# A change to a kernel

A Trainium2 kernel in raw Bass. Each change is traced through the code before it is run; then its result is given, and at the end why.

## The inputs

From the reference program:

~~~python
D_MODEL = 1024
BATCH = 1
SEQ = 4096
DEPTH = 1
DEC_BATCH = 1
DEC_SEQ = 64
PAST_LEN = 4096
CHUNK = 64
RET_HEADS = 4
RET_DK = D_MODEL // 8
RET_DV = D_MODEL // 8
RET_WIDTH = RET_HEADS * RET_DV
ATT_HEAD_DIM = 64
ATT_Q_HEADS = (D_MODEL // 2) // ATT_HEAD_DIM
ATT_KV_HEADS = 2
ATT_GROUP = ATT_Q_HEADS // ATT_KV_HEADS
ATT_WIDTH = ATT_Q_HEADS * ATT_HEAD_DIM
WINDOW = 128
MIX_WIDTH = RET_WIDTH + ATT_WIDTH
IN_WIDTH = (2 * RET_HEADS * RET_DK + RET_HEADS * RET_DV + RET_WIDTH
            + ATT_WIDTH + 2 * ATT_KV_HEADS * ATT_HEAD_DIM + ATT_WIDTH)
ROPE_BASE = 10000.0
NORM_EPS = 1e-6
GN_EPS = 1e-5
kernel_name = "hymba_retention_swa_sink_stream_step"
_drawn_inputs = setup_inputs
def setup_inputs(seed: int = 0) -> dict:
    key = jax.random.key(seed)
    ks = jax.random.split(key, 16)
    f = jnp.float32
    D = D_MODEL
    x_prompt = jax.random.normal(ks[0], (BATCH, SEQ, D), f)
    x_sample = jax.random.normal(ks[1], (DEC_BATCH, DEC_SEQ, D), f)
    c_prompt = jax.random.normal(ks[2], (BATCH, D), f)
    c_sample = jax.random.normal(ks[3], (DEC_BATCH, D), f)
    state_ret = 0.5 * jax.random.normal(ks[4], (DEPTH, DEC_BATCH, RET_HEADS, RET_DK, RET_DV), f)
    cache_k = jax.random.normal(ks[5], (DEPTH, DEC_BATCH, WINDOW, ATT_KV_HEADS, ATT_HEAD_DIM), f)
    cache_v = jax.random.normal(ks[6], (DEPTH, DEC_BATCH, WINDOW, ATT_KV_HEADS, ATT_HEAD_DIM), f)
    norm_g = 1.0 + 0.02 * jax.random.normal(ks[7], (DEPTH, D), f)
    w_ada = 0.5 * jax.random.normal(ks[8], (DEPTH, D, 3 * D), f) * D ** -0.5
    b_ada = 0.01 * jax.random.normal(ks[9], (DEPTH, 3 * D), f)
    w_in = jax.random.normal(ks[10], (DEPTH, D, IN_WIDTH), f) * D ** -0.5
    sink = 0.5 * jax.random.normal(ks[11], (DEPTH, ATT_Q_HEADS), f)
    w_out = jax.random.normal(ks[12], (DEPTH, MIX_WIDTH, D), f) * MIX_WIDTH ** -0.5
    final_g = 1.0 + 0.02 * jax.random.normal(ks[13], (D,), f)
    return {"x_prompt": x_prompt, "x_sample": x_sample, "c_prompt": c_prompt, "c_sample": c_sample,
            "state_ret": state_ret, "cache_k": cache_k, "cache_v": cache_v,
            "norm_g": norm_g, "w_ada": w_ada, "b_ada": b_ada, "w_in": w_in, "sink": sink,
            "w_out": w_out, "final_g": final_g}
def setup_inputs(seed=0):
    import zlib
    import numpy as np
    out = dict(_drawn_inputs(seed))
    spreads = {}
    factors = {'sink': 38.765, 'final_g': 7.524}
    for name, (base, spread) in spreads.items():
        noise = np.random.default_rng([zlib.crc32(name.encode()), seed]).standard_normal(out[name].shape)
        drawn = base * np.exp(spread * noise) if base else spread * noise
        out[name] = __import__('jax').numpy.asarray(drawn.astype(out[name].dtype))
    for name, factor in factors.items():
        out[name] = (out[name] * factor).astype(out[name].dtype)
    return out
~~~

## The kernel

This version passes the check below. Parts that the changes do not touch are left out, as marked.

~~~python
from contextlib import ExitStack
import concourse.bass as bass
from concourse import mybir
F32 = mybir.dt.float32
F32R = mybir.dt.float32r
ALU = mybir.AluOpType
ACT = mybir.ActivationFunctionType
P = 128
D = 1024
KC = D // P
SEQ = 4096
NT = SEQ // P
SAMPLE = NT
HALF = P // 2
COLS = 512
RH = 4
DK = 128
HD = 64
QH = 8
IN_W = 3328
OFF_RQ, OFF_RK, OFF_RV, OFF_RG, OFF_AQ, OFF_KV, OFF_AG = 0, 512, 1024, 1536, 2048, 2560, 2816
KV = 256
# ... lines 23 to 25 left out
SCORE_SCALE = HD ** -0.5
MASKED = -1e30
def build_program(nc, x_prompt, x_sample, c_prompt, c_sample, state_ret, cache_k, cache_v, norm_g, w_ada,
# ... lines 29 to 32 left out
    with ctx:
        def sb(name, shape, dt=F32, where=ctx):
            return where.enter_context(nc.sbuf_tensor(name, shape, dt))
        def sem(name):
            return ctx.enter_context(nc.semaphore(name))
# ... lines 38 to 43 left out
        ident = sb("ident", [P, P])
# ... lines 45 to 53 left out
        zero = small[:, 25:26]
# ... lines 55 to 86 left out
        h_scale = tiny_a[:, 108:124].rearrange("p (k c) -> p k c", c=2)
        h_shift = tiny_a[:, 124:140].rearrange("p (k c) -> p k c", c=2)
        mod_rows = s_t
        bias_rows = sb("bias_rows", [P, COLS], F32, phase_a)
# ... lines 91 to 111 stand in the diff
        mask = sb("mask", [P, 2, 2 * P])
        kv_cache = sb("kv_cache", [P, 3 * P])
        tiny_b = sb("tiny_b", [P, 64])
        neg_sink = tiny_b[:, 0:8]
        s_max = tiny_b[:, 8:16]
        s_bias = tiny_b[:, 16:24]
# ... lines 118 to 121 left out
        rden = tiny_b[:, 56:64]
# ... lines 123 to 125 left out
        bank = [ctx.enter_context(nc.psum_tensor(f"bank{i}", [P, COLS], F32)) for i in range(8)]
        za0, za1, xb0, xb1, qs_b, ky_b, out_b, upd_b = bank
        zb0, zb1, zb2, s0_b, s1_b, t0_b, t1_b, pv_b = bank
        c_loaded, mod_loaded, tab_loaded, state_loaded = (sem(n) for n in ("c_loaded", "mod_loaded", "tab_loaded", "state_loaded"))
        stage_loaded = [sem(f"stage{n}_loaded") for n in range(4)]
# ... lines 131 to 133 left out
        w_hi_done, w_lo_done, gate_rows, gate_stored, b_rows_loaded = (
            sem(n) for n in ("w_hi_done", "w_lo_done", "gate_rows", "gate_stored", "b_rows_loaded"))
        x_loaded, rope_loaded, h_stored, yr_stored = (sem(n) for n in ("x_loaded", "rope_loaded", "h_stored", "yr_stored"))
        ssq_done, rstd_mean, rstd_done, xn_done, x_transposed, h_done, hi_done, lo_done = (
            sem(n) for n in ("ssq_done", "rstd_mean", "rstd_done", "xn_done", "x_transposed", "h_done", "hi_done", "lo_done"))
        za_ready = sem("za_ready")
        zq_read, q_done, q_transposed, qt_done, zk_read, k_done, k_transposed, kt_done = (
            sem(n) for n in ("zq_read", "q_done", "q_transposed", "qt_done", "zk_read", "k_done", "k_transposed", "kt_done"))
        q_mul, k_mul = sem("q_mul"), sem("k_mul")
        vdec_done, v_done, rg_tanh, rg_done, s_ready, st_done, out_ready, upd_ready, state_done = (
            sem(n) for n in ("vdec_done", "v_done", "rg_tanh", "rg_done", "s_ready", "st_done", "out_ready",
                             "upd_ready", "state_done"))
        gn_stat_done, gn_mv_done, gn_var_done, gn_rstd_done, gn_done, yr_done, yr_transposed, yrt_done = (
            sem(n) for n in ("gn_stat_done", "gn_mv_done", "gn_var_done", "gn_rstd_done", "gn_done", "yr_done",
                             "yr_transposed", "yrt_done"))
        state_out = sem("state_out")
        fixed_loaded, hb_loaded, yr_loaded, cache_loaded, newer_loaded, kv_out = (
            sem(n) for n in ("fixed_loaded", "hb_loaded", "yr_loaded", "cache_loaded", "newer_loaded", "kv_out"))
# ... lines 152 to 165 stand in the diff
        fsq0_done, fsq_done, fsum_done, fmean_done, frstd_done, fin_done = (
            sem(n) for n in ("fsq0_done", "fsq_done", "fsum_done", "fmean_done", "frstd_done", "fin_done"))
        block = ctx.enter_context(nc.Block())
        def wait(eng, s, value):
            if not (isinstance(value, int) and value <= 0):
                eng.wait_ge(s, value)
        def heads(ap, n=RH):
# ... lines 173 to 178 stand in the diff
                   for g, off in enumerate((OFF_RQ, OFF_RK, OFF_RV, OFF_RG)) for s in range(2)]
        pieces += [("gate", w_ada_k[:, 2 * s:2 * s + 2, 2 * D:3 * D]) for s in range(4)]
        N_EARLY = len(pieces)
# ... lines 182 to 194 stand in the diff
        ada_no = {n: i for i, n in enumerate(n for n, p in enumerate(pieces) if p[0] in ("ada", "gate"))}
        def stage_view(n):
            ap = stages[slot_of[n]]
            if pieces[n][0] == "ada":
                return ap
            width = {"w": COLS, "gate": D, "kv": KV}[pieces[n][0]]
            return ap.rearrange("p (k n) -> p k n", n=width)
        def wait_piece_used(eng, n):
            if n in split_no:
                eng.wait_ge(w_lo_done, split_no[n] + 1)
            else:
                eng.wait_ge(ada_used, ada_no[n] + 1)
        def load_piece(eng, n):
# ... lines 208 to 214 stand in the diff
            if pieces[n][0] == "kv":
                return (wkvl if low else wkvh)[:, :, :]
            g, k = pieces[n][2:]
            return (wl if low else wh)[:, g, k:k + 4, :]
        def free_of_phase_a(eng, n):
            if n > N_EARLY:
                eng.wait_ge(za_ready, 4 * SAMPLE + pieces[n][2] + 1)
        def split_hi(act, n):
            arrived(act, n)
            free_of_phase_a(act, n)
            nc.scalar.activation(part_of(n, False), stage_view(n), ACT.Copy).then_inc(w_hi_done, 1)
        def split_lo(dve, n):
            dve.wait_ge(w_hi_done, split_no[n] + 1)
            nc.vector.tensor_tensor(part_of(n, True), stage_view(n), part_of(n, False).bitcast(F32),
                                    ALU.subtract).then_inc(w_lo_done, 1)
        FIRST_W, FIRST_GATE = KC, KC + 8
        def phase_tiles(eng, slot, last):
            slot(0, 0)
            slot(0, 1)
            with eng.Fori(1, NT // 2 - 1) as i:
                slot(i, 0)
                slot(i, 1)
            for t in range(NT - 2, last + 1):
                slot(t // 2, t % 2)
        def key_rows(rows, e):
            return rows[:, 0:2 * P].rearrange("p (g e d) -> p g e d", g=2, e=2)[:, :, e, :]
        def cached(rows, half, newer):
            at = slice(HALF * half, HALF * (half + 1))
# ... lines 243 to 248 stand in the diff
        def _(sp):
            for c, src in enumerate((c_prompt, c_sample)):
                sp.dma_start(c_in[:, c, :], src.rearrange("b (p k) -> (b p) k", k=KC)).then_inc(c_loaded, 16)
            sp.dma_start(ident[:, :], ident_tab).then_inc(c_loaded, 16)
# ... lines 253 to 255 left out
            with nc.allow_non_contiguous_dma(reason="a few short columns"):
                sp.dma_start(g_col, norm_g.rearrange("a (k p) -> (a p) k", p=P)).then_inc(mod_loaded, 16)
                sp.dma_start(b_col, b_ada[:, 0:2 * D].rearrange("a (k p) -> (a p) k", p=P)).then_inc(mod_loaded, 16)
# ... lines 259 to 262 left out
            sp.dma_start(qdec[:, :], qdec_tab.partition_broadcast(P)).then_inc(tab_loaded, 16)
# ... lines 264 to 273 left out
            def slot(i, u):
# ... lines 275 to 304 left out
                if static(i) and t == SAMPLE:
                    sp.wait_ge(state_done, NT)
                    sp.dma_start(ret_prompt.rearrange("h k v -> k h v"), heads(state[:, :])).then_inc(state_out, 16)
            phase_tiles(sp, slot, SAMPLE + 1)
            sp.wait_ge(state_done, NT + 1)
            sp.dma_start(ret_sample.rearrange("h k v -> k h v"), heads(state_s[:, :])).then_inc(state_out, 16)
# ... lines 311 to 314 left out
                load_piece(sp, n)
            sp.wait_ge(yr_stored, 16 * (SAMPLE + 1))
            sp.wait_ge(gate_stored, 32)
# ... lines 318 to 333 stand in the diff
                if not static(i) or t >= 2:
                    wait(sp, fin_done, t - 1)
                    if static(i) and t - 2 == SAMPLE:
# ... lines 337 to 342 stand in the diff
                        wait(sp, pv_ready, 2 * (t - 1))
                        wait(sp, v_shifted, t - 1)
                        for dst, src in cached(kv_rows[u], 0, 1):
                            sp.dma_start(dst, src).then_inc(newer_loaded, 16)
# ... lines 347 to 355 left out
                if static(i) and t in (NT - 1, SAMPLE):
                    sp.wait_ge(kv_done, t + 1)
# ... lines 358 to 368 left out
        def _(pool):
# ... lines 370 to 381 left out
            def slot(i, u):
# ... lines 383 to 385 left out
                if not static(i) or t >= 1:
                    wait(pool, gn_mv_done, t)
                    wait(pool, gn_done, t - 1)
                    nc.gpsimd.tensor_tensor(gn_var, gn_mv[:, :, 1], gn_eps, ALU.add).then_inc(gn_var_done, 1)
                    wait(pool, gn_var_done, t)
                    nc.gpsimd.tensor_tensor(gn_rstd, gn_var, neg_half[:, 0:4], ALU.pow).then_inc(gn_rstd_done, 1)
                if static(i) and t == NT - 2:
                    pool.wait_ge(xn_done, NT)
                    nc.gpsimd.memset(xt0[0:HALF, :], 0.0).then_inc(b_set, 1)
            pool.wait_ge(const_set, 2)
            prep(0, 0)
            phase_tiles(pool, slot, SAMPLE + 1)
# ... lines 398 to 404 stand in the diff
                front = not static(i) or t <= SAMPLE
# ... lines 406 to 414 stand in the diff
                        pool.wait_ge(cache_loaded, 6 * 16)
                        nc.gpsimd.tensor_copy(v_prev[:, :], kv_cache[:, 2 * P:3 * P]).then_inc(v_shifted, 1)
                    else:
                        nc.gpsimd.tensor_tensor(v_prev[:, :], kv_rows[1 - u][:, 2 * P:3 * P], zero.to_broadcast([P, P]),
                                                ALU.add).then_inc(v_shifted, 1)
                if static(i) and t == SAMPLE:
                    pool.wait_ge(y_stored[0], 16 * (NT // 2))
                    nc.gpsimd.memset(xt0[0:HALF, :], 0.0).then_inc(b_set, 1)
                if back:
                    xr = xts[1 - u]
                    wait(pool, xb_loaded[1 - u], 16 * (i + u))
                    wait(pool, o0_read, t)
                    nc.gpsimd.tensor_tensor(xr[:, 0:COLS], xr[:, 0:COLS], o_part[:, :], ALU.add).then_inc(x0_added, 1)
                    wait(pool, o1_read, t)
                    nc.gpsimd.tensor_tensor(xr[:, COLS:D], xr[:, COLS:D], o_part1[:, :], ALU.add).then_inc(x1_added, 1)
                    wait(pool, fsq_done, t)
                    wait(pool, fin_done, t - 1)
                    nc.gpsimd.tensor_tensor(meansq, ssq[:, 0:1], ssq[:, 1:2], ALU.add).then_inc(fsum_done, 1)
# ... lines 433 to 438 left out
        def _(act):
# ... lines 440 to 447 left out
            def modulate(i, u, sample=False):
# ... lines 449 to 456 left out
                for k in range(KC):
                    src = (xb0 if k < 4 else xb1)[:, (k % 4) * P + lo:(k % 4 + 1) * P]
                    last = nc.scalar.activation(hf[:, k, lo:P], src, ACT.Identity, bias=h_shift[:, k, c:c + 1],
                                                scale=h_scale[:, k, c:c + 1])
                last.then_inc(h_done, 1)
            def slot(i, u):
                t = 2 * i + u
                front = not static(i) or t <= SAMPLE
                back = not static(i) or t >= 1
# ... lines 466 to 496 left out
            def softmax(i, u, half):
                t = 2 * i + u
                n = 2 * t + half + 1
                wait(act, bias_done, n)
                for j in range(4):
                    h = 4 * half + j
                    nc.scalar.activation(s_row[:, j, :], s_row[:, j, :], ACT.Exp, bias=s_bias[:, h:h + 1],
                                         scale=SCORE_SCALE, accum_out=row_sum[:, h:h + 1])
                wait(act, sarg_done, n)
                nc.scalar.activation(sink_exp[:, 4 * half:4 * half + 4], sink_arg[:, 4 * half:4 * half + 4],
                                     ACT.Exp).then_inc(exp_done, 1)
            def p_out(i, u, half):
# ... lines 509 to 515 stand in the diff
                back = not static(i) or 1 <= t <= SAMPLE + 1
                prev = (i + (u - 1) // 2, (u + 1) % 2)
                if front:
                    wait(act, zb_ready, 3 * t + 1)
                    wait(act, pv_ready, 2 * (t - 1))
                    wait(act, v_shifted, t - 1)
                    lo = HALF if static(i) and t == SAMPLE else 0
                    keys = zb0[lo:P, 0:P].rearrange("p (g d) -> p g d", g=2).unsqueeze(2).to_broadcast([P - lo, 2, 2, HD])
                    nc.scalar.activation(kv_rows[u][lo:P, 0:2 * P].rearrange("p (g e d) -> p g e d", g=2, e=2), keys, ACT.Copy)
                    nc.scalar.activation(kv_rows[u][lo:P, 2 * P:3 * P], zb0[lo:P, P:2 * P], ACT.Copy).then_inc(kv_done, 1)
                if back:
                    softmax(*prev, 0)
# ... lines 528 to 534 stand in the diff
                if back:
                    p_out(*prev, 0)
# ... lines 537 to 559 stand in the diff
                    wait(act, ag_done, t + 1 if front else t)
                    wait(act, fsum_done, t - 1)
                    nc.scalar.activation(zb2[:, :], xr[:, 0:COLS], ACT.Square, scale=D ** -0.5, accum_out=ssq[:, 0:1]).then_inc(fsq0_done, 1)
                    wait(act, x1_added, t)
                    wait(act, fsq0_done, t)
                    nc.scalar.activation(zb2[:, :], xr[:, COLS:D], ACT.Square, scale=D ** -0.5, accum_out=ssq[:, 1:2]).then_inc(fsq_done, 1)
            phase_tiles(act, slot_b, SAMPLE + 1)
        @block.vector
        def _(dve):
# ... lines 569 to 572 left out
            V.scalar_tensor_tensor(c_silu, tT, 1.0, cT, ALU.add, ALU.mult).then_inc(c_ready, 1)
            dve.wait_ge(c_ready, 1)
            V.tensor_scalar(c_silu, c_silu, 0.5, None, ALU.mult).then_inc(c_ready, 1)
# ... lines 576 to 597 left out
            def slot(i, u):
                t = 2 * i + u
                front = not static(i) or t <= SAMPLE
                back = not static(i) or t >= 1
# ... lines 602 to 614 left out
                if back:
# ... lines 616 to 624 left out
                    for h in range(RH):
                        cols = slice(h * DK, (h + 1) * DK)
                        last = V.scalar_tensor_tensor(st[:, cols], st[:, cols], GAMMA[h] ** P, upd_b[:, cols], ALU.mult, ALU.add)
# ... lines 628 to 633 left out
                    for h in range(RH):
                        cols = slice(h * DK, (h + 1) * DK)
# ... lines 636 to 669 left out
                if static(i) and t == 1:
                    dve.wait_ge(ada_used, KC + 4)
                    dve.wait_ge(b_rows_loaded, 32)
                    for j in range(2):
                        rows = slice(32 * j, 32 * j + 2)
                        last = V.tensor_tensor(bias_rows[rows, :], upd_b[rows, :], bias_rows[rows, :], ALU.add)
# ... lines 676 to 685 left out
            for j in range(4):
                dst = (h_shift if j < 2 else h_scale)[:, 4 * (j % 2):4 * (j % 2) + 4, :]
                bias = b_col[:, 4 * j:4 * j + 4].unsqueeze(2).to_broadcast([P, 4, 2])
                last = V.tensor_tensor(dst, turned[:, :, 32 * j:32 * j + 2], bias, ALU.add)
            last.then_inc(mod_rows_out, 1)
            dve.wait_ge(mod_rows_out, 2)
            V.scalar_tensor_tensor(h_scale, h_scale, 1.0, g_col.unsqueeze(2).to_broadcast([P, KC, 2]), ALU.add,
                                   ALU.mult).then_inc(mod_ready, 1)
# ... lines 694 to 697 left out
            def split_hb(i, u):
# ... lines 699 to 702 left out
                wait(dve, bh_hi, t + 1)
                V.tensor_tensor(hl0[:, :, :], hf[:, :, :], hh0[:, :, :].bitcast(F32), ALU.subtract).then_inc(b_split, 1)
            split_lo(dve, N_EARLY)
            split_hb(0, 0)
# ... lines 707 to 713 stand in the diff
                t = 2 * i + u
                n = 2 * t + half + 1
                wait(dve, p_transposed, n - 1)
                wait(dve, sb_ready, n)
                wait(dve, sarg_done, n - 1)
                m = mask[:, 1 if static(i) and t == 0 else 0, :]
# ... lines 720 to 726 stand in the diff
                hs = slice(4 * half, 4 * half + 4)
                wait(dve, s_masked, n)
                wait(dve, exp_done, n - 2)
                V.scalar_tensor_tensor(s_bias[:, hs], s_max[:, hs], -SCORE_SCALE, neg_sink[:, hs], ALU.mult,
                                       ALU.min).then_inc(bias_done, 1)
                wait(dve, bias_done, n)
                V.tensor_tensor(sink_arg[:, hs], s_bias[:, hs], neg_sink[:, hs], ALU.subtract).then_inc(sarg_done, 1)
            def p_out(i, u, half):
# ... lines 735 to 741 stand in the diff
                V.scalar_tensor_tensor(xts[u][:, :], xts[u][:, :], rstd, fin_g[:, :], ALU.mult, ALU.mult).then_inc(fin_done, 1)
            def slot_b(i, u):
                t = 2 * i + u
                front = not static(i) or t <= SAMPLE
                back = not static(i) or 1 <= t <= SAMPLE + 1
                prev = (i + (u - 1) // 2, (u + 1) % 2)
                nxt = (i + (u + 1) // 2, (u + 1) % 2)
                if back:
                    mask_max(*prev, 0)
                if not static(i) or t >= 2:
                    final(i - 1, u)
                if static(i) and t == 0:
                    for n in range(N_EARLY + 5, len(pieces)):
                        split_lo(dve, n)
                if back:
# ... lines 757 to 786 stand in the diff
                    V.tensor_copy(yh[:, 0:4, :], yr_in[:, :, :]).then_inc(yr_hi, 1)
                    wait(dve, yr_hi, t + 1)
# ... lines 789 to 804 stand in the diff
            mm = nc.tensor.matmul
            def dense(out, xh, xl, weights, part=(0, 1, 2), chunks=range(KC), first=True, last=True):
                w_hi, w_lo = weights
                passes = [(xh, w_hi), (xh, w_lo), (xl, w_hi)]
                for n in part:
                    a, b = passes[n]
                    for k in chunks:
                        ins = mm(out, a[:, k, :], b[:, k, :], start=first and n == part[0] and k == chunks[0],
                                 stop=last and n == part[-1] and k == chunks[-1])
                return ins
            def group(g):
                return wh[:, g], wl[:, g]
# ... lines 817 to 837 left out
            def slot(i, u):
                t = 2 * i + u
                front = not static(i) or t <= SAMPLE
                back = not static(i) or t >= 1
# ... lines 842 to 905 left out
                if static(i) and t == 1:
                    pe.wait_ge(state_done, 1)
                    for s in range(4):
                        n = FIRST_GATE + s
                        arrived(pe, n)
                        for kk in range(2):
                            for j in range(2):
                                last = mm(upd_b[32 * j:32 * j + 2, :], c_silu[:, 2 * s + kk, :],
                                          stage_view(n)[:, kk, j * COLS:(j + 1) * COLS], start=s == 0 and kk == 0,
                                          stop=s == 3 and kk == 1, tile_position=(0, 32 * j))
                        last.then_inc(ada_used, 1)
                    pe.wait_ge(gate_rows, 1)
            phase_tiles(pe, slot, SAMPLE + 1)
            def scores(i, u, half):
# ... lines 920 to 933 stand in the diff
                wait(pe, exp_done, 2 * t + half + 1)
# ... lines 935 to 943 stand in the diff
                t = 2 * i + u
                wait(pe, pt0_done, 2 * t + half + 1)
# ... lines 946 to 958 stand in the diff
                front = not static(i) or t <= SAMPLE
                back = not static(i) or t >= 1
                prev = (i + (u - 1) // 2, (u + 1) % 2)
                if front:
                    wait(pe, b_split, t + 1)
                    wait(pe, o0_read, t - 1)
                    if static(i) and t == 0:
                        pe.wait_ge(w_lo_done, 9)
                        pe.wait_ge(v_done, SAMPLE + 1)
                    dense(zb0[:, 0:KV], hh0, hl0, (wkvh, wkvl)).then_inc(zb_ready, 1)
                if back:
                    scores(*prev, 0)
                if front:
                    wait(pe, o1_read, t - 1)
                    if static(i) and t == 0:
                        pe.wait_ge(w_lo_done, 11)
                        pe.wait_ge(rg_done, SAMPLE + 1)
                    dense(zb1[:, :], hh0, hl0, group(0)).then_inc(zb_ready, 1)
                if back:
                    turn_p(*prev, 0)
                    scores(*prev, 1)
                if front:
                    wait(pe, ag_done, t)
                    wait(pe, fsq_done, t - 1)
                    if static(i) and t == 0:
                        pe.wait_ge(w_lo_done, 13)
                    dense(zb2[:, :], hh0, hl0, group(1), part=(0,), last=False)
                if back:
                    weigh(*prev, 0)
                if front:
                    dense(zb2[:, :], hh0, hl0, group(1), part=(1, 2), first=False).then_inc(zb_ready, 1)
                if back:
                    turn_p(*prev, 1)
                    wait(pe, yr_split, t)
                    wait(pe, kv_done, t + 1 if front else t)
# ... lines 994 to 1022 stand in the diff
                    wait(pe, ya_lo, t)
                    dense(zb0[:, :], yh, yl, group(2), chunks=range(4, 8), first=False).then_inc(o0_ready, 1)
                    dense(zb1[:, :], yh, yl, group(3), chunks=range(4, 8), first=False).then_inc(o1_ready, 1)
            phase_tiles(pe, slot_b, SAMPLE + 1)
def tables():
# ... lines 1028 to 1030 left out
    row = np.arange((NT + 1) * P).astype(f)
# ... lines 1032 to 1034 left out
    rope = np.concatenate([cos, -sin, sin], axis=1).astype(f).reshape(NT + 1, P, 192)
# ... lines 1036 to 1072 left out
~~~

## The check

Each version is built for the chip and then run in the instruction-level simulator with its race detector on. The run must end, and the outputs must be finite and agree with the reference within bounds. A version can fail by a data race, a semaphore race, a deadlock, NaN or inf, wrong values, a read of memory that it has not written, or a refusal by the build. The simulator fills memory that was never written with NaN and refuses most reads of bytes that still belong to an earlier tile.

## Change 1, to the kernel above

~~~diff
--- before.py
+++ after.py
@@ -91,21 +91,22 @@
         phase_a.close()
         wkvh = sb("wkvh", [P, KC, KV], F32R)
         wkvl = sb("wkvl", [P, KC, KV], F32R)
-        p_t = sb("p_t", [P, 8, P])
+        p_t = sb("p_t", [P, 2, 4, P])
         s_row = sb("s_row", [P, 4, 2 * P])
         o_part = sb("o_part", [P, COLS])
-        ya_row = sb("ya_row", [P, COLS])
-        gate_s = sb("gate_s", [P, D])
-        gate_p = sb("gate_p", [P, D])
+        gate_t = sb("gate_t", [P, COLS])
+        ya_f = sb("ya_f", [P, COLS])
+        out_gate = sb("out_gate", [P, D])
         xt1 = sb("xt1", [P, D])
         yr_in = sb("yr_in", [P, 4, P])
         yh = sb("yh", [P, KC, P], F32R)
         yl = sb("yl", [P, KC, P], F32R)
-        aq_row = sb("aq_row", [P, COLS])
+        aq_row = sb("aq_row", [P, QH, 2, HD], F32R)
         kv_rows = [sb(f"kv_row{u}", [P, 3 * P]) for u in range(2)]
         v_prev = sb("v_prev", [P, P])
-        aq_t = sb("aq_t", [P, 4, P])
-        ak_t = sb("ak_t", [P, 2, 2 * P])
+        aq_t = sb("aq_t", [P, QH, P], F32R)
+        ak_h = sb("ak_h", [P, 2, 2 * P], F32R)
+        ak_l = sb("ak_l", [P, 2, 2 * P], F32R)
         a_gates = [sb(f"a_gate{u}", [P, COLS]) for u in range(2)]
         o_part1 = sb("o_part1", [P, COLS])
         fin_g = sb("fin_g", [P, D])
@@ -152,14 +153,16 @@
         xb_loaded = [sem(f"xb{u}_loaded") for u in range(2)]
         y_stored = [sem(f"y{u}_stored") for u in range(2)]
         b_set, b_split, bh_hi, zb_ready = (sem(n) for n in ("b_set", "b_split", "bh_hi", "zb_ready"))
-        kv_done, aq_done, qk_transposed, aqt_done, akt_done, k_shifted, v_shifted = (
-            sem(n) for n in ("kv_done", "aq_done", "qk_transposed", "aqt_done", "akt_done", "k_shifted", "v_shifted"))
+        kv_done, aq_hi, aq_lo, qk_transposed, aqt_done, ak_hi, ak_lo, k_shifted, v_shifted = (
+            sem(n) for n in ("kv_done", "aq_hi", "aq_lo", "qk_transposed", "aqt_done", "ak_hi", "ak_lo", "k_shifted",
+                             "v_shifted"))
         sb_ready, s_masked, bias_done, sarg_done, exp_done, p_transposed, pt0_done, pt1_done, pv_ready = (
             sem(n) for n in ("sb_ready", "s_masked", "bias_done", "sarg_done", "exp_done", "p_transposed", "pt0_done",
                              "pt1_done", "pv_ready"))
-        ag_tanh, ag_done, den_done, rden_done, pv_scaled, ya_done, ya_transposed, ya_hi, ya_lo = (
-            sem(n) for n in ("ag_tanh", "ag_done", "den_done", "rden_done", "pv_scaled", "ya_done", "ya_transposed",
+        ag_tanh, ag_done, den_done, rden_done, gate_scaled, gate_turned, ya_done, ya_hi, ya_lo = (
+            sem(n) for n in ("ag_tanh", "ag_done", "den_done", "rden_done", "gate_scaled", "gate_turned", "ya_done",
                              "ya_hi", "ya_lo"))
+        gate_out = sem("gate_out")
         yr_hi, yr_split, yr_used, o0_ready, o1_ready, o0_read, o1_read, x0_added, x1_added = (
             sem(n) for n in ("yr_hi", "yr_split", "yr_used", "o0_ready", "o1_ready", "o0_read", "o1_read", "x0_added",
                              "x1_added"))
@@ -173,6 +176,7 @@
             return ap.rearrange("p (h d) -> p h d", h=n)
         w_in_k = w_in.rearrange("(k p) n -> p k n", p=P)
         w_out_k = w_out.rearrange("(k p) n -> p k n", p=P)
+        w_out_a = [w_out[COLS + g * KV:COLS + (g + 1) * KV, :].rearrange("(j d) n -> d j n", d=HD) for g in range(2)]
         w_ada_k = w_ada.rearrange("(p k) n -> p k n", k=KC)
         pieces = [("ada", w_ada_k[:, k, 0:2 * D]) for k in range(KC)]
         pieces += [("w", w_in_k[:, 4 * s:4 * s + 4, off:off + COLS], g, 4 * s)
@@ -182,13 +186,14 @@
         pieces += [("kv", w_in_k[:, :, OFF_KV:OFF_KV + KV])]
         pieces += [("w", w_in_k[:, 4 * s:4 * s + 4, off:off + COLS], g, 4 * s)
                    for g, off in ((0, OFF_AQ), (1, OFF_AG)) for s in range(2)]
-        pieces += [("w", w_out_k[:, 4 * s:4 * s + 4, off:off + COLS], g, 4 * s)
-                   for g, off in ((2, 0), (3, COLS)) for s in range(2)]
+        for g, off in ((2, 0), (3, COLS)):
+            pieces += [("w", w_out_k[:, 0:4, off:off + COLS], g, 0)]
+            pieces += [("w", [w[:, :, off:off + COLS] for w in w_out_a], g, 4)]
         slot_of, turn_of, turns = [], [], [0] * 4
         for n in range(len(pieces)):
             s = n % 4 if n < N_EARLY else n % 2
             slot_of.append(s)
-            turns[s] += 1
+            turns[s] += len(pieces[n][1]) if isinstance(pieces[n][1], list) else 1
             turn_of.append(turns[s])
         split_pieces = [n for n, p in enumerate(pieces) if p[0] in ("w", "kv")]
         split_no = {n: i for i, n in enumerate(split_pieces)}
@@ -208,7 +213,11 @@
             before = [m for m in range(n) if slot_of[m] == slot_of[n]]
             if before:
                 wait_piece_used(eng, before[-1])
-            eng.dma_start(stage_view(n), pieces[n][1]).then_inc(stage_loaded[slot_of[n]], 16)
+            if isinstance(pieces[n][1], list):
+                for g, src in enumerate(pieces[n][1]):
+                    eng.dma_start(stage_view(n)[g * HD:(g + 1) * HD], src).then_inc(stage_loaded[slot_of[n]], 16)
+            else:
+                eng.dma_start(stage_view(n), pieces[n][1]).then_inc(stage_loaded[slot_of[n]], 16)
         def arrived(eng, n):
             eng.wait_ge(stage_loaded[slot_of[n]], 16 * turn_of[n])
         def part_of(n, low):
@@ -243,6 +252,8 @@
             of = slice(HALF * newer, HALF * (newer + 1))
             keys = cache_k[of, :].rearrange("p (g d) -> p g d", g=2)
             return [(key_rows(rows, e)[at], keys) for e in range(2)] + [(rows[at, 2 * P:3 * P], cache_v[of, :])]
+        def by_pairs(ap):
+            return ap.rearrange("p (g j d) -> p j g d", g=2, j=4)
         def static(i):
             return isinstance(i, int)
         @block.sync
@@ -318,16 +329,17 @@
             sp.wait_ge(state_out, 32)
             sp.wait_ge(yr_done, SAMPLE + 1)
             sp.dma_start(mask[:, :, :], mask_tab).then_inc(fixed_loaded, 16)
-            sp.dma_start(neg_sink, sink.partition_broadcast(P)).then_inc(fixed_loaded, 16)
-            sp.dma_start(gate_p[:, :], gate_dram[0:1, :].partition_broadcast(P)).then_inc(fixed_loaded, 16)
+            with nc.allow_non_contiguous_dma(reason="eight sinks, in the heads' order of the pairs"):
+                for g in range(2):
+                    sp.dma_start(neg_sink.rearrange("p (j g) -> p j g", g=2)[:, :, g],
+                                 sink[:, 4 * g:4 * g + 4].partition_broadcast(P)).then_inc(fixed_loaded, 16)
+            sp.dma_start(out_gate[:, :], gate_dram[0:1, :].partition_broadcast(P)).then_inc(fixed_loaded, 16)
             sp.dma_start(fin_g[:, :], final_g.partition_broadcast(P)).then_inc(fixed_loaded, 16)
             for n in range(N_EARLY + 5, len(pieces)):
                 load_piece(sp, n)
             for half in range(2):
                 for dst, src in cached(kv_cache, half, 0):
                     sp.dma_start(dst, src).then_inc(cache_loaded, 16)
-            sp.wait_ge(w_lo_done, len(split_pieces))
-            sp.dma_start(gate_s[:, :], gate_dram[1:2, :].partition_broadcast(P)).then_inc(fixed_loaded, 16)
             def slot_b(i, u):
                 t = 2 * i + u
                 front = not static(i) or t <= SAMPLE
@@ -337,6 +349,9 @@
                         sp.dma_start(y_sample, xts[u][HALF:P, :]).then_inc(y_stored[u], 16)
                     else:
                         sp.dma_start(y_prompt[bass.ts(t - 2, P), :], xts[u][:, :]).then_inc(y_stored[u], 16)
+                if static(i) and t == SAMPLE + 1:
+                    sp.wait_ge(o1_read, NT)
+                    sp.dma_start(out_gate[:, :], gate_dram[1:2, :].partition_broadcast(P)).then_inc(fixed_loaded, 16)
                 if front:
                     wait(sp, y_stored[u], 16 * i)
                     if static(i) and t == SAMPLE:
@@ -398,7 +413,9 @@
             pool.wait_ge(yr_stored, 16 * (SAMPLE + 1))
             pool.wait_ge(yr_done, SAMPLE + 1)
             pool.wait_ge(state_out, 32)
-            nc.gpsimd.memset(ak_t[:, :, 0:P], 0.0)
+            for ak in (ak_h, ak_l):
+                nc.gpsimd.tensor_tensor(ak[:, :, 0:P], zero.unsqueeze(1).to_broadcast([P, 2, P]),
+                                        zero.unsqueeze(1).to_broadcast([P, 2, P]), ALU.add)
             nc.gpsimd.memset(v_prev[:, :], 0.0).then_inc(b_set, 1)
             def slot_b(i, u):
                 t = 2 * i + u
@@ -406,9 +423,12 @@
                 back = not static(i) or 1 <= t <= SAMPLE + 1
                 if front and (not static(i) or 1 <= t < SAMPLE):
                     wait(pool, sb_ready, 2 * t)
-                    wait(pool, akt_done, t)
-                    nc.gpsimd.tensor_tensor(ak_t[:, :, 0:P], ak_t[:, :, P:2 * P],
-                                            zero.unsqueeze(1).to_broadcast([P, 2, P]), ALU.add).then_inc(k_shifted, 1)
+                    wait(pool, ak_hi, t)
+                    wait(pool, ak_lo, t)
+                    for ak in (ak_h, ak_l):
+                        last = nc.gpsimd.tensor_tensor(ak[:, :, 0:P], ak[:, :, P:2 * P].bitcast(F32),
+                                                       zero.unsqueeze(1).to_broadcast([P, 2, P]), ALU.add)
+                    last.then_inc(k_shifted, 1)
                 if front and (not static(i) or t >= 1):
                     wait(pool, pv_ready, 2 * t)
                     if static(i) and t == SAMPLE:
@@ -509,7 +529,7 @@
                 t = 2 * i + u
                 wait(act, p_transposed, 2 * t + half + 1)
                 wait(act, pv_ready, 2 * t + half)
-                nc.scalar.activation(p_t[:, 0:4, :].rearrange("p b r -> p (b r)"), t0_b[:, :], ACT.Copy).then_inc(pt0_done, 1)
+                nc.scalar.activation(p_t[:, 0].rearrange("p b r -> p (b r)"), t0_b[:, :], ACT.Copy).then_inc(pt0_done, 1)
             def slot_b(i, u):
                 t = 2 * i + u
                 front = not static(i) or t <= SAMPLE
@@ -528,7 +548,9 @@
                 if front:
                     wait(act, zb_ready, 3 * t + 2)
                     wait(act, qk_transposed, t)
-                    nc.scalar.activation(aq_row[:, :], zb1[:, :], ACT.Copy).then_inc(aq_done, 1)
+                    wait(act, aqt_done, t)
+                    nc.scalar.activation(aq_row[:, :, 0, :].rearrange("p (j g) d -> p j g d", g=2), by_pairs(zb1[:, :]),
+                                         ACT.Copy).then_inc(aq_hi, 1)
                 if static(i) and t == 0:
                     for n in range(N_EARLY + 5, len(pieces)):
                         split_hi(act, n)
@@ -537,23 +559,27 @@
                     softmax(*prev, 1)
                 if front:
                     wait(act, zb_ready, 3 * t + 3)
-                    wait(act, ya_done, t - 1)
-                    nc.scalar.activation(a_gates[u][:, :], zb2[:, :], ACT.Tanh, scale=0.5).then_inc(ag_tanh, 1)
+                    wait(act, gate_turned, t - 1)
+                    nc.scalar.activation(a_gates[u][:, :].rearrange("p (j g d) -> p j g d", j=4, g=2), by_pairs(zb2[:, :]),
+                                         ACT.Tanh, scale=0.5).then_inc(ag_tanh, 1)
                 if back:
                     p_out(*prev, 1)
-                    wait(act, ya_transposed, t)
+                    wait(act, ya_done, t)
                     wait(act, o1_ready, t - 1)
-                    nc.scalar.activation(yh[:, 4:8, :].rearrange("p k r -> p (k r)"), s0_b[:, :], ACT.Copy).then_inc(ya_hi, 1)
+                    nc.scalar.activation(yh[:, 4:8, :].rearrange("p k r -> p (k r)"), ya_f[:, :], ACT.Copy).then_inc(ya_hi, 1)
                 if front:
                     wait(act, qk_transposed, t + 1)
                     wait(act, sb_ready, 2 * t)
-                    nc.scalar.activation(aq_t[:, :, :].rearrange("p k r -> p (k r)"), t0_b[:, :], ACT.Copy).then_inc(aqt_done, 1)
+                    for b, src in enumerate((t0_b, t1_b)):
+                        last = nc.scalar.activation(aq_t[:, 4 * b:4 * b + 4, :].rearrange("p k r -> p (k r)"), src[:, :],
+                                                    ACT.Copy)
+                    last.then_inc(aqt_done, 1)
                     if static(i) and t == SAMPLE:
-                        nc.scalar.activation(ak_t[:, :, 0:P], t1_b[:, 2 * P:4 * P].rearrange("p (g r) -> p g r", g=2), ACT.Copy)
+                        nc.scalar.activation(ak_h[:, :, 0:P], s1_b[:, 2 * P:4 * P].rearrange("p (g r) -> p g r", g=2), ACT.Copy)
                     else:
                         wait(act, k_shifted, t)
-                    nc.scalar.activation(ak_t[:, :, P:2 * P], t1_b[:, 0:2 * P].rearrange("p (g r) -> p g r", g=2),
-                                         ACT.Copy).then_inc(akt_done, 1)
+                    nc.scalar.activation(ak_h[:, :, P:2 * P], s1_b[:, 0:2 * P].rearrange("p (g r) -> p g r", g=2),
+                                         ACT.Copy).then_inc(ak_hi, 1)
                 if back:
                     xr = xts[1 - u]
                     wait(act, x0_added, t)
@@ -707,7 +733,7 @@
             for n in range(N_EARLY + 1, N_EARLY + 5):
                 split_lo(dve, n)
             dve.wait_ge(b_set, 2)
-            dve.wait_ge(fixed_loaded, 64)
+            dve.wait_ge(fixed_loaded, 80)
             V.tensor_scalar(neg_sink, neg_sink, -1.0, None, ALU.mult).then_inc(const_set, 1)
             dve.wait_ge(const_set, 3)
             def mask_max(i, u, half):
@@ -720,7 +746,7 @@
                 V.memset(spare, 0.0)
                 for j in range(4):
                     h = 4 * half + j
-                    src = (s1_b if j % 2 else s0_b)[:, (j // 2) * 256:(j // 2 + 1) * 256]
+                    src = (s0_b, s1_b)[j // 2][:, (j % 2) * 2 * P:(j % 2 + 1) * 2 * P]
                     last = V.tensor_tensor_reduce(out=s_row[:, j, :], in0=src, in1=m, scale=1.0, scalar=MASKED,
                                                   op0=ALU.add, op1=ALU.max, accum_out=s_max[:, h:h + 1])
                 last.then_inc(s_masked, 1)
@@ -735,7 +761,7 @@
                 t = 2 * i + u
                 wait(dve, p_transposed, 2 * t + half + 1)
                 wait(dve, pv_ready, 2 * t + half)
-                V.tensor_copy(p_t[:, 4:8, :].rearrange("p b r -> p (b r)"), t1_b[:, :]).then_inc(pt1_done, 1)
+                V.tensor_copy(p_t[:, 1].rearrange("p b r -> p (b r)"), t1_b[:, :]).then_inc(pt1_done, 1)
             def final(i, u):
                 t = 2 * i + u
                 wait(dve, frstd_done, t + 1)
@@ -757,30 +783,47 @@
                     p_out(*prev, 0)
                     mask_max(*prev, 1)
                 if front:
+                    wait(dve, aq_hi, t + 1)
+                    V.tensor_tensor(aq_row[:, :, 1, :].rearrange("p (j g) d -> p j g d", g=2), by_pairs(zb1[:, :]),
+                                    aq_row[:, :, 0, :].rearrange("p (j g) d -> p j g d", g=2).bitcast(F32),
+                                    ALU.subtract).then_inc(aq_lo, 1)
                     wait(dve, ag_tanh, t + 1)
-                    V.scalar_tensor_tensor(a_gates[u][:, :], a_gates[u][:, :], 1.0, zb2[:, :], ALU.add,
-                                           ALU.mult).then_inc(ag_done, 1)
-                if back:
-                    p_out(*prev, 1)
+                    ag = a_gates[u][:, :].rearrange("p (j g d) -> p j g d", j=4, g=2)
+                    V.scalar_tensor_tensor(ag, ag, 1.0, by_pairs(zb2[:, :]), ALU.add, ALU.mult).then_inc(ag_done, 1)
+                if back:
                     wait(dve, exp_done, 2 * t)
-                    wait(dve, pv_scaled, t - 1)
+                    wait(dve, gate_scaled, t - 1)
                     V.tensor_tensor(den, row_sum, sink_exp, ALU.add).then_inc(den_done, 1)
                     wait(dve, den_done, t)
                     V.reciprocal(rden, den).then_inc(rden_done, 1)
                     wait(dve, rden_done, t)
-                    wait(dve, pv_ready, 2 * t)
-                    wait(dve, ya_transposed, t - 1)
-                    V.tensor_tensor(heads(ya_row[:, :], QH), heads(pv_b[:, :], QH),
-                                    rden.unsqueeze(2).to_broadcast([P, QH, HD]), ALU.mult).then_inc(pv_scaled, 1)
-                    wait(dve, pv_scaled, t)
-                    V.scalar_tensor_tensor(ya_row[:, :], ya_row[:, :], 0.5, a_gates[1 - u][:, :], ALU.mult,
-                                           ALU.mult).then_inc(ya_done, 1)
+                    wait(dve, ag_done, t)
+                    V.scalar_tensor_tensor(heads(a_gates[1 - u][:, :], QH), heads(a_gates[1 - u][:, :], QH), 0.5,
+                                           rden.unsqueeze(2).to_broadcast([P, QH, HD]), ALU.mult,
+                                           ALU.mult).then_inc(gate_scaled, 1)
+                    p_out(*prev, 1)
                 if not static(i) or t + 1 <= SAMPLE:
                     split_hb(*nxt)
                 if back:
+                    wait(dve, gate_turned, t)
+                    wait(dve, pv_ready, 2 * t)
+                    wait(dve, ya_hi, t - 1)
+                    wait(dve, ya_lo, t - 1)
+                    V.tensor_copy(gate_t[:, :], s0_b[:, :]).then_inc(gate_out, 1)
+                    wait(dve, gate_out, t)
+                    V.tensor_tensor(ya_f[:, :], pv_b[:, :], gate_t[:, :], ALU.mult).then_inc(ya_done, 1)
                     wait(dve, ya_hi, t)
-                    V.tensor_tensor(yl[:, 4:8, :].rearrange("p k r -> p (k r)"), s0_b[:, :],
+                    wait(dve, ya_done, t)
+                    V.tensor_tensor(yl[:, 4:8, :].rearrange("p k r -> p (k r)"), ya_f[:, :],
                                     yh[:, 4:8, :].rearrange("p k r -> p (k r)").bitcast(F32), ALU.subtract).then_inc(ya_lo, 1)
+                if front:
+                    wait(dve, ak_hi, t + 1)
+                    wait(dve, k_shifted, min(t, SAMPLE - 1) if static(i) else t)
+                    if static(i) and t == SAMPLE:
+                        V.tensor_tensor(ak_l[:, :, 0:P], s1_b[:, 2 * P:4 * P].rearrange("p (g r) -> p g r", g=2),
+                                        ak_h[:, :, 0:P].bitcast(F32), ALU.subtract)
+                    V.tensor_tensor(ak_l[:, :, P:2 * P], s1_b[:, 0:2 * P].rearrange("p (g r) -> p g r", g=2),
+                                    ak_h[:, :, P:2 * P].bitcast(F32), ALU.subtract).then_inc(ak_lo, 1)
                 if front:
                     wait(dve, yr_loaded, 16 * (t + 1))
                     wait(dve, yr_used, t)
@@ -789,16 +832,13 @@
                     V.tensor_tensor(yl[:, 0:4, :], yr_in[:, :, :], yh[:, 0:4, :].bitcast(F32), ALU.subtract).then_inc(yr_split, 1)
                 if back:
                     if static(i) and t == SAMPLE + 1:
-                        dve.wait_ge(fixed_loaded, 80)
-                        gate = gate_s
-                    else:
-                        gate = gate_p
+                        dve.wait_ge(fixed_loaded, 96)
                     wait(dve, o0_ready, t)
                     wait(dve, x0_added, t - 1)
-                    V.tensor_tensor(o_part[:, :], zb0[:, :], gate[:, 0:COLS], ALU.mult).then_inc(o0_read, 1)
+                    V.tensor_tensor(o_part[:, :], zb0[:, :], out_gate[:, 0:COLS], ALU.mult).then_inc(o0_read, 1)
                     wait(dve, o1_ready, t)
                     wait(dve, x1_added, t - 1)
-                    V.tensor_tensor(o_part1[:, :], zb1[:, :], gate[:, COLS:D], ALU.mult).then_inc(o1_read, 1)
+                    V.tensor_tensor(o_part1[:, :], zb1[:, :], out_gate[:, COLS:D], ALU.mult).then_inc(o1_read, 1)
             phase_tiles(dve, slot_b, SAMPLE + 2)
         @block.tensor
         def _(pe):
@@ -920,14 +960,15 @@
                 t = 2 * i + u
                 if half == 0:
                     wait(pe, aqt_done, t + 1)
-                    wait(pe, akt_done, t + 1)
-                    wait(pe, ya_lo, t)
+                    wait(pe, ak_hi, t + 1)
+                    wait(pe, ak_lo, t + 1)
+                    wait(pe, gate_out, t)
                 wait(pe, s_masked, 2 * t + half)
                 for j in range(4):
-                    h = 4 * half + j
-                    rows = slice(HD * (h % 2), HD * (h % 2) + HD)
-                    last = mm((s1_b if j % 2 else s0_b)[:, (j // 2) * 256:(j // 2 + 1) * 256], aq_t[rows, h // 2, :],
-                              ak_t[rows, half, :], start=True, stop=True)
+                    dst = (s0_b, s1_b)[j // 2][:, (j % 2) * 2 * P:(j % 2 + 1) * 2 * P]
+                    q = aq_t[:, 4 * half + j, :]
+                    mm(dst, q, ak_h[:, j % 2, :], start=True, stop=False)
+                    last = mm(dst, q, ak_l[:, j % 2, :], start=False, stop=True)
                 last.then_inc(sb_ready, 1)
             def turn_p(i, u, half):
                 t = 2 * i + u
@@ -935,9 +976,9 @@
                 wait(pe, pt0_done, 2 * t + half)
                 wait(pe, pt1_done, 2 * t + half)
                 for j in range(4):
+                    at = 2 * (j % 2) + j // 2
                     for s in range(2):
-                        b = 2 * j + s
-                        last = nc.tensor.transpose((t0_b if b < 4 else t1_b)[:, (b % 4) * P:(b % 4 + 1) * P],
+                        last = nc.tensor.transpose((t0_b, t1_b)[s][:, at * P:(at + 1) * P],
                                                    s_row[:, j, s * P:(s + 1) * P], ident[:, :])
                 last.then_inc(p_transposed, 1)
             def weigh(i, u, half):
@@ -946,13 +987,13 @@
                 wait(pe, pt1_done, 2 * t + half + 1)
                 if half == 0:
                     wait(pe, v_shifted, t)
-                    wait(pe, pv_scaled, t)
-                for j in range(4):
-                    h = 4 * half + j
-                    dst = pv_b[:, h * HD:(h + 1) * HD]
-                    mm(dst, p_t[:, 2 * j, :], v_prev[:, half * HD:(half + 1) * HD], start=True, stop=False)
-                    last = mm(dst, p_t[:, 2 * j + 1, :], kv_rows[u][:, 2 * P + half * HD:2 * P + (half + 1) * HD],
-                              start=False, stop=True)
+                    wait(pe, ya_done, t)
+                for s in range(2):
+                    for g in range(2):
+                        cols = slice(g * HD, (g + 1) * HD)
+                        v = v_prev[:, cols] if s == 0 else kv_rows[u][:, 2 * P + g * HD:2 * P + (g + 1) * HD]
+                        last = mm(pv_b[cols, half * 2 * P:(half + 1) * 2 * P], v, p_t[:, s, 2 * g:2 * g + 2, :],
+                                  start=s == 0, stop=s == 1, tile_position=(0, g * HD))
                 last.then_inc(pv_ready, 1)
             def slot_b(i, u):
                 t = 2 * i + u
@@ -994,29 +1035,33 @@
                     if static(i) and t == 1:
                         pe.wait_ge(w_lo_done, len(split_pieces))
                     dense(zb0[:, :], yh, yl, group(2), chunks=range(4), last=False)
-                    weigh(*prev, 1)
-                    wait(pe, aq_done, t + 1 if front else t)
-                    dense(zb1[:, :], yh, yl, group(3), chunks=range(4), last=False).then_inc(yr_used, 1)
-                    wait(pe, ya_done, t)
+                    wait(pe, gate_scaled, t)
                     wait(pe, s_masked, 2 * t)
                     for b in range(4):
-                        last = nc.tensor.transpose(s0_b[:, b * P:(b + 1) * P], ya_row[:, b * P:(b + 1) * P], ident[:, :])
-                    last.then_inc(ya_transposed, 1)
-                if front:
-                    wait(pe, aq_done, t + 1)
+                        last = nc.tensor.transpose(s0_b[:, b * P:(b + 1) * P], a_gates[1 - u][:, b * P:(b + 1) * P], ident[:, :])
+                    last.then_inc(gate_turned, 1)
+                    weigh(*prev, 1)
+                    wait(pe, aq_lo, t + 1 if front else t)
+                    dense(zb1[:, :], yh, yl, group(3), chunks=range(4), last=False).then_inc(yr_used, 1)
+                if front:
+                    wait(pe, aq_hi, t + 1)
+                    wait(pe, aq_lo, t + 1)
                     wait(pe, kv_done, t + 1)
                     wait(pe, pt0_done, 2 * t)
                     wait(pe, pt1_done, 2 * t)
-                    for b in range(4):
-                        nc.tensor.transpose(t0_b[:, b * P:(b + 1) * P], aq_row[:, b * P:(b + 1) * P], ident[:, :])
+                    for h in range(QH):
+                        nc.tensor.transpose((t0_b, t1_b)[h // 4][:, (h % 4) * P:(h % 4 + 1) * P],
+                                            aq_row[:, h, :, :].rearrange("p e d -> p (e d)").bitcast(F32), ident[:, :])
                     sources = [kv_rows[u]]
                     if static(i) and t == SAMPLE:
                         pe.wait_ge(cache_loaded, 6 * 16)
                         pe.wait_ge(newer_loaded, 3 * 16)
                         sources.append(kv_cache)
+                    wait(pe, s_masked, 2 * t)
+                    wait(pe, ak_lo, t)
                     for s, src in enumerate(sources):
                         for g in range(2):
-                            last = nc.tensor.transpose(t1_b[:, (2 * s + g) * P:(2 * s + g + 1) * P],
+                            last = nc.tensor.transpose(s1_b[:, (2 * s + g) * P:(2 * s + g + 1) * P],
                                                        src[:, g * P:(g + 1) * P], ident[:, :])
                     last.then_inc(qk_transposed, 1)
                 if back:
~~~

### Trace

1. The diff, in order.
- Buffers: `p_t` is reshaped. `gate_t`, `ya_f`, `out_gate`, `ak_h` and `ak_l` are new. `aq_row` and `aq_t` double and become F32R. `ya_row`, `gate_s`, `gate_p` and `ak_t` go.
- Semaphores: `aq_hi/aq_lo`, `ak_hi/ak_lo`, `gate_scaled`, `gate_turned` and `gate_out` replace `aq_done`, `akt_done`, `pv_scaled` and `ya_transposed`.
- Pieces: output rows 512 and up load as two DMAs, and `turns` counts two.
- SP: two sink DMAs, one `out_gate`, reloaded at slot 33.
- Pool: initialises and shifts both key parts.
- ACT: head order by pairs, `yh` from `ya_f`, queries from `t0_b` and `t1_b`, keys from `s1_b`.
- DVE: `fixed_loaded` 80 then 96, low parts, gate scaling, `ya_f`.
- PE: F32R scores, regrouped turns, transposed PV in `pv_b`, gate turns in `s0_b`.

2. Space. Removed words per partition: 512+1024+1024+512+512+512 = 4096. Added: 512+512+1024+1024+1024+512+512 = 5120. Growth is 4096 bytes. The phase totals stand partly in left-out lines, so no sum can be formed.

3. Does the list piece keep its count? Its two DMAs raise `stage_loaded` by 32, and `turns[s] += len(...)` adds 2. `arrived` waits `16 * turn_of[n]`, the full count of both, and `wait_piece_used` precedes both. The destination `stage_view(n)[g*64:(g+1)*64]` is [64,4,512], and "(j d) n -> d j n" has the same shape. The piece count and the indices `g, k` are as before.

4. Head order. New index 2j+g means head 4g+j. `by_pairs` puts head 4g+j at block (j,g). `neg_sink` viewed "(j g)" takes `sink[:, 4*g:4*g+4]`. Scores use query `4*half+j` with key group `j % 2`, and 2·pair+g has parity g. Row sums, sinks and `rden` keep that order. In `turn_p`, `at = 2*(j%2)+j//2`, so `p_t[:, s, 2g:2g+2]` holds the two pairs of group g. PV lands at partition 64g+d, column block 2·half+pair. The turned gate block b has partition 64g+d for pair b, and the weight chunk 4+j has row 512+(4g+j)·64+d. All agree.

5. Score arithmetic. The turned `aq_row` has hi on partitions 0–63 and lo on 64–127. The keys are duplicated over e, so each contraction gives (hi+lo)·k. Adding `ak_l` with `start=False` restores the key's low part. Each destination has 256 columns of one bank. The next head's start clears bank bits only after the previous pair of matmuls has finished its group, leaving the data intact.

6. PV accumulation. Order is s0g0, s0g1, s1g0, s1g1. Could g1's start clear g0's bits? g0 writes quadrants 0–1 and g1 writes quadrants 2–3. The Trainium skill's PSUM page clears only the quadrants written, so the groups are independent. The half 1 start leaves half 0 data. `tile_position=(0, g*HD)` equals the output start partition.

7. PSUM reuse in slot t.
- `s0_b`: gate turns wait `s_masked` 2t; next scores wait `gate_out` t.
- `s1_b`: key turns wait `s_masked` 2t and `ak_lo` t; next scores wait `ak_hi` and `ak_lo` t+1.
- `zb1`: DVE reads after `aq_hi`; PE overwrites after `aq_lo` t+1.
- `t0_b/t1_b`: query turns wait both p-copies at 2t; next scores wait `aqt_done`.
- `pv_b`: weigh for tile t-1 waits `ya_done` t-1, from the preceding slot.
No bank is left with two engines unordered.

8. SBUF reuse. `gate_t` is rewritten after `ya_hi` t-1, which followed `ya_done` t-1. `ya_f` waits both of its readers. `yl[:, 4:8]` follows `ya_hi` t, which waited `o1_ready` t-1. `a_gates[u]` is rewritten after `gate_turned` t-1, the turn of tile t-2. `rden` and `den` are guarded by `gate_scaled` t-1 and `den_done` t. Same-engine reads after writes have waits too.

9. Key shift. Slot 0: Pool zeroes both old halves before the `b_set` increment, and DVE waits `b_set` 2 before tile 0 is scored. Slot 1: Pool waits `sb_ready` 2, `ak_hi` 1, `ak_lo` 1; ACT waits `k_shifted` 1, and so does DVE. Slot 31 gives 31. At 32 Pool does not shift; DVE uses min(32,31)=31. ACT passed 31 earlier and has `sb_ready` 64. No write overlaps a read.

10. Deadlock, middle trip t=10. PE issues zb0, scores 19, zb1, turn 19, scores 20, zb2, weigh 19, turn 20. DVE masks 20, makes `aq_lo` 11, needs `ag_tanh` 11, which needs `zb_ready` 33; PE reaches that with the first p-copies alone. DVE then scales gates with `exp_done` 20, copies p for half 1, and PE turns gates and weighs half 1. DVE moves `ya_f`, ACT gives `ya_hi`, PE has already turned queries and keys, ACT gives `ak_hi` 11, DVE `ak_lo` 11. PE's closing matmuls need only `ya_lo` 10. `yr_used` 10 was raised before them. No cycle. Slot 0 skips the back parts. At slot 33 PE waits `aq_lo` 33, already there.

11. Gate reload. The first five fixed DMAs give 80. The sixth is issued after `o1_read` 32, that is after tile 31 has used the prompt gate, so a wait for 80 cannot be met by it. DVE waits 96 at slot 33. SP's earlier wait there is `fin_done` 32, raised by DVE near the start of slot 33, before its wait for 96.

12. Are operands legal? F32R tiles are written by ACT, DVE and Pool arithmetic, not memset, and transposes bitcast them back to F32. DVE instructions take one PSUM input each. One shape is open: `V.scalar_tensor_tensor(ag, ag, 1.0, by_pairs(zb2[:, :]), ...)` has three free dims with steps 64, 256, 1, which do not merge, beside an immediate. The Trainium skill's DVE operands page says the three-pattern 3-D tensor_tensor layout has no immediates; it does not give the layout of this instruction. The question remains a risk of a refusal. The sink slice `sink[:, ...]` needs a two-dimensional `sink`, whose declaration is left out; `b_ada[:, ...]` is treated that way.

13. Weighing. No race, lost value or cycle was found. The riskiest new access to memory is the `s1_b` bank, shared by scores, turned keys and two readers, closed by `wait(pe, ak_lo, t + 1)`. What remains is a build refusal, over the three-dimensional scalar_tensor_tensor or the 4 KiB growth. The forecast is a pass.

Verdict before the run: it passes the check (chance of passing: 66 in 100).

### Result

The version was refused by the build.

~~~text
AssertionError: scalar_tensor_tensor: in1 lowers to [[512, 128], [64, 4], [256, 2], [1, 64]], which has 3 free dimensions of more than one element; the compiler back end takes at most two besides the partition dimension (contiguous dimensions merge: slice or rearrange the operand so that they do, or issue one scalar_tensor_tensor per outer index) (the compiler back end: "ScalarTensorTensor instruction requires 2D or 3D inputs")
  line 593, in build_program: @block.vector
  line 842, in _: phase_tiles(dve, slot_b, SAMPLE + 2)
  line 241, in phase_tiles: slot(0, 0)
  line 792, in slot_b: V.scalar_tensor_tensor(ag, ag, 1.0, by_pairs(zb2[:, :]), ALU.add, ALU.mult).then_inc(ag_done, 1)
~~~

## Trying a fix

Step 12 left this open: line 792's `in1`, `by_pairs(zb2[:, :])`, keeps free dimensions [64, 4], [256, 2] and [1, 64], three where two are allowed. Fixing g merges the first and last into one run of 256. `tensor_tensor` on `zb1` is another instruction and stays.

~~~diff
--- before.py
+++ after.py
@@ -790,5 +790,8 @@
                     wait(dve, ag_tanh, t + 1)
                     ag = a_gates[u][:, :].rearrange("p (j g d) -> p j g d", j=4, g=2)
-                    V.scalar_tensor_tensor(ag, ag, 1.0, by_pairs(zb2[:, :]), ALU.add, ALU.mult).then_inc(ag_done, 1)
+                    for g in range(2):
+                        last = V.scalar_tensor_tensor(ag[:, :, g, :], ag[:, :, g, :], 1.0, by_pairs(zb2[:, :])[:, :, g, :],
+                                                      ALU.add, ALU.mult)
+                    last.then_inc(ag_done, 1)
                 if back:
                     wait(dve, exp_done, 2 * t)
~~~

For each g, `ag` has free dimensions [128, 4] and [1, 64], and `zb2` one run, within two. The two instructions write disjoint blocks, and only the last raises `ag_done`, so every count stays. No buffer is added. The tensor block follows the vector block in the build, so its new matmul shapes, such as `p_t[:, s, 2 * g:2 * g + 2, :]` beside a two-dimensional output, may still be refused, or the run may show a hidden fault. A pass is more likely. Chance of passing: 70 in 100.

The patched version failed with a data race.

~~~text
RaceCondition: Single-core race (core 0)
WRITE(out_gate) without proper synchronization with prior op READ(stage01) which is Activation instruction #444, but this WRITE is only synchronized with Activation instructions through #443. The current op is SDMA packets on HWDGE queue of SP (qSPDynamicHW) engines 0,1,2,3,4,5,6,7,8,9,10,11,12,13,14,15 (#176 on engine 0).
Prior Instruction I-887 : ACT Activation wait:S[za_ready]>=130 out=[dt.float32r@wh_set+4096:[[16384, 128], [1, 2048]]] in=[dt.float32@stage01_set+2048:[[4096, 128], [1, 2048]], 0, 1, 0] func=ActivationFunctionType.Copy  update:S[w_hi_done]++1
Current Instruction I-234 :  SP DMACopy out=[dt.float32@out_gate_set:[[1024, 128], [1, 1024]]] in=[dt.float32@gate_scratch_set:[[0, 128], [1, 1024]]] queue=qSPDynamicHW mode=Copy oob_is_err=True cce_op=AluOpType.bypass single_packet=False ant_dge_precooked=True  update:S[fixed_loaded]+=16
~~~

### A second try, on top of the first

The refusal is gone; a fault that it hid shows. SP's first `out_gate` load overwrites `stage01` while ACT instruction #444, the split that waits `za_ready` 130, may still read from word 2048. The removed SP wait for `w_lo_done` had kept `gate_s` out of staging; `gate_p` loaded without it. Counted from `wkvh`, `gate_s` held words 7168–8191, `gate_p` 8192–9215; `out_gate` now holds 7680–8703. `stage01` has 4096 words and likely fills 4096–8191, between the early-written `wkvl` and `gate_p`. The change's declaration order set this off. Restoring the wait before the first load would deadlock: DVE needs `fixed_loaded` 80 before its last splits. Instead 512 words must precede `out_gate`. `o_part1` serves, first written in slot 1 after `o1_ready`, behind PE's wait for all splits.

~~~diff
--- before.py
+++ after.py
@@ -97,4 +97,5 @@
         gate_t = sb("gate_t", [P, COLS])
         ya_f = sb("ya_f", [P, COLS])
+        o_part1 = sb("o_part1", [P, COLS])
         out_gate = sb("out_gate", [P, D])
         xt1 = sb("xt1", [P, D])
@@ -109,5 +110,4 @@
         ak_l = sb("ak_l", [P, 2, 2 * P], F32R)
         a_gates = [sb(f"a_gate{u}", [P, COLS]) for u in range(2)]
-        o_part1 = sb("o_part1", [P, COLS])
         fin_g = sb("fin_g", [P, D])
         mask = sb("mask", [P, 2, 2 * P])
~~~

`out_gate` then starts at word 8192 and `xt1` at 9216, the places of `gate_p` and `xt1` in the passing kernel. `gate_t`, `ya_f` and `o_part1` lie over staging but are written only behind the full `w_lo_done`. The space total is unchanged. The buffers from `kv_rows` on still stand at other offsets than in the passing kernel and could meet another phase A tensor, and later slots have yet to be shown clean. A pass is likelier than not. Chance of passing: 68 in 100.

The patched version passed the check.

The run confirms both cures for the check; the patched version was not run on a chip. The first patch had passed the build, so the run tested the `o_part1` move separately. The place of `stage01` stays a guess at left-out declarations, as its "likely" says: the race shows the overlap with `out_gate`, not its bounds. No wait is added, nothing of the change is undone, and the 4096-byte growth stays. The price is two DVE instructions for one.

## Why change 1 failed

Two rules decide the case. The build's message gives the first: a `scalar_tensor_tensor` operand may keep at most two free dimensions of more than one element after merging, and a dimension merges with the next inner one only if its step equals that one's step times its count. Flat [P, 512] operands met it before the change. The second: buffers declared after `phase_a.close()` may reuse bytes still in use, so their first write must be ordered after the last use of those bytes. Before, declaration order and SP's wait provided this.

On a chip. The build refuses this version, so no program exists and nothing reaches a chip.

The trace in hindsight. Step 12 reached the line and found correctly that the steps 64, 256, 1 do not merge, but called it only "a risk of a refusal", and step 13 set a pass above it. The contrast stood in the code: the change moves this instruction's operands from flat [P, 512] to four dimensions, while the other changed `scalar_tensor_tensor` keeps two free dimensions through `heads`. Step 12 gave one shape for the whole instruction; it is that of `by_pairs(zb2[:, :])` alone, for `ag` is contiguous and merges to one dimension.

Step 2 counted the growth correctly, but a total does not show which bytes a buffer reuses. For the new buffers, step 8 checked only later rewrites, and step 11 counted the first `out_gate` load without asking whether its bytes were free. Step 1 did not list the removed SP wait for `w_lo_done`. That wait, before one gate load and not the other, was the printed clue that position mattered; the staging declarations are left out. Step 13's "No race, lost value or cycle was found" therefore missed a race. Its claims that the riskiest new access is the `s1_b` bank and that only a build refusal remains were false.

To carry over. When a change gives a `scalar_tensor_tensor` a rearranged operand, write out each operand's steps and counts, merge what is contiguous, and expect a refusal if more than two free dimensions of more than one element are left. When it reorders or resizes buffers that reuse closed space, recount their offsets and ask what each removed wait protected.
